# A change to a kernel

A Trainium2 kernel in Tile. Each change is traced through the code before it is run; then its result is given, and at the end why.

## The inputs

From the reference program:

~~~python
D_MODEL = 1024
BATCH = 1
SEQ = 256
DEPTH = 1
D_MIX = D_MODEL
HG_WIDTH = D_MIX // 2
HG_DK = 128
HG_DV = 128
HG_HEADS = HG_WIDTH // HG_DV
HG_CHUNK = 64
NSA_WIDTH = D_MIX - HG_WIDTH
NSA_DH = 64
NSA_HEADS = NSA_WIDTH // NSA_DH
NSA_KV_HEADS = 2
NSA_GROUP = NSA_HEADS // NSA_KV_HEADS
CMP_LEN = 32
CMP_STRIDE = 16
SLC_LEN = 64
SLC_TOPK = 16
WIN = 512
Q_BLOCK = 128
PLE_DIM = 256
PEER_HEADS = 8
PEER_NKEYS = 128
PEER_N = PEER_NKEYS * PEER_NKEYS
PEER_DKEY = 256
PEER_TOPK = 16
PEER_TOKEN_BLOCK = 128
EPS = 1e-6
KV_WIDTH = NSA_KV_HEADS * NSA_DH
SPLIT_SIZES = (HG_WIDTH, HG_WIDTH, HG_WIDTH, HG_WIDTH, NSA_WIDTH,
               KV_WIDTH, KV_WIDTH, KV_WIDTH, KV_WIDTH, KV_WIDTH, KV_WIDTH, 3 * NSA_HEADS)
SPLIT_POINTS = tuple(int(v) for v in np.cumsum(SPLIT_SIZES)[:-1])
D_IN = int(sum(SPLIT_SIZES))
DEPTH_2 = 2
GRID_W = 64
CTX_LEN = 256
N_MIXERS = 4
HEAD_DIM = 64
ROPE_THETA = 10000.0
NA_HEADS = 16
NA_WIN_H = 8
NA_WIN_W = 16
GQA_HEADS = 16
SWA_HEADS = 16
def setup_inputs(seed=0):
    out = dict(first_inputs(seed))
    for name, value in second_inputs(seed + 1).items():
        if name != "x":
            out[name + "_2"] = value
    return out
def setup_inputs(seed=0):
    import zlib
    import numpy as np
    out = dict(_drawn_inputs(seed))
    spreads = {}
    factors = {'hg_lb_logits': 5.987,
     'hg_out_norm': 4.235,
     'nsa_q_norm': 3.884,
     'nsa_k_norm': 4.191,
     'cmp_pe': 2.918,
     'nsa_out_norm': 3.095,
     'ffn_norm': 2.823,
     'ple_gate_norm': 8.0,
     'ada_b_2': 3.045,
     'norm_mix_2': 8.0,
     'norm_ffn_2': 8.0,
     'norm_final_2': 2.718,
     'na_rpb_2': 8.0,
     'gqa_q_gain_2': 8.0,
     'gqa_k_gain_2': 8.0}
    for name, (base, spread) in spreads.items():
        noise = np.random.default_rng([zlib.crc32(name.encode()), seed]).standard_normal(out[name].shape)
        drawn = base * np.exp(spread * noise) if base else spread * noise
        out[name] = __import__('jax').numpy.asarray(drawn.astype(out[name].dtype))
    for name, factor in factors.items():
        out[name] = (out[name] * factor).astype(out[name].dtype)
    return out
~~~

## The kernel

This version passes the check below. Parts that the changes do not touch are left out, as marked.

~~~python
import math
from contextlib import ExitStack, contextmanager
import numpy as np
import concourse.bass as bass
import concourse.tile as tile
from concourse import mybir
from concourse._compat import with_exitstack
import concourse._compat as _compat
def _warn_once_fixed(msg, *args, **kwargs):
    kwargs.pop("level", None)
    pass
_compat.warn_once_per_call_stack = _warn_once_fixed
# ... lines 13 to 18 left out
FT = mybir.dt.float32
FR = mybir.dt.float32r
# ... lines 21 to 24 left out
OP = mybir.AluOpType
AX = mybir.AxisListType
PSUM = bass.MemoryType.PSUM
T = 256
D = 1024
KT = 8
EPS = 1e-6
BIG = 1e30
NADA = 32
AEV = 1
EARLY = 110
# ... lines 36 to 42 stand in the diff
E1 = 3
H1 = 3
S1 = 3
S2 = 0
C1 = 1
C2 = 2
ADA_BUFS = 4
HID = 2816
FTL = HID // 128
(G_MIX, G_FFN, G_PLE, G_NM0, G_NM1, G_NF0, G_NF1) = range(7)
class K:
# ... lines 54 to 61 stand in the diff
            kw["reuse_waits"] = "tile"
        return ctx.enter_context(self.tc.tile_pool(name=name, bufs=bufs, **kw))
    def uid(self, s):
        self.n += 1
        return f"{s}_{self.n}"
    def t(self, pool, shape, dt, tag, bufs=None):
        kw = {} if bufs is None else {"bufs": bufs}
        return pool.tile(shape, dt, name=self.uid(tag), tag=tag, **kw)
# ... lines 70 to 74 left out
    def dump(self, name, ap, dst=None):
        if name in self.dbg:
            o = self.dbg[name]
            self.nc.sync.dma_start(o if dst is None else dst(o), ap)
    def wload(self, src, shape=None, sub=None):
        nc = self.nc
        n = 1024 if shape is None else int(np.prod(shape))
        raw = self.t(self.wraw, [128, 1024], FT, "wraw")
        view = raw[:, :n]
        if shape is not None:
            names = " ".join("abc"[:len(shape)])
            view = view.rearrange(f"p ({names}) -> p {names}", **dict(zip("abc", shape)))
        nc.sync.dma_start(view, src)
        hi = self.t(self.whi, [128, 1024], FR, "whi")
        lo = self.t(self.wlo, [128, 1024], FR, "wlo")
        nc.scalar.activation(hi[:, :n], raw[:, :n], AF.Copy)
        (sub or nc.vector).tensor_sub(lo[:, :n], raw[:, :n], hi[:, :n].bitcast(FT))
        return hi, lo
    def psum(self, ctx, **banks):
        self.banks = banks
        self.pp = self.pool(ctx, self.uid("psum"), 1, PSUM)
        self.turn = dict(rot=0, acc=0)
    def bank(self, tag):
        return self.t(self.pp, [128, 512], FT, tag, self.banks[tag])
    def turns(self, tag, of):
        if tag in self.banks:
            return self.bank(tag)
        self.turn[tag] += 1
        return self.bank(of[self.turn[tag] % 2])
    def rot(self):
        return self.turns("rot", ("s", "pj"))
    def acc(self):
        return self.turns("acc", ("pt", "po"))
    def mm3(self, ps, a, b, first, last):
        mm = self.nc.tensor.matmul
        mm(ps, a[0], b[0], start=first, stop=False)
        mm(ps, a[0], b[1], start=False, stop=False)
        mm(ps, a[1], b[0], start=False, stop=last)
    def stat_cols(self, w, c0, x, N, ps, m=128):
        hi, lo = self.wunit(w, c0)
        self.stat_unit(hi, lo, x, N, ps)
# ... lines 116 to 130 stand in the diff
            if u < len(units) - tail:
                for k, a, b in ks:
                    for x, ps in zip(xs, pss):
                        self.mm3(ps[:, :n], x(k), (a, b), k == 0, k == kt - 1)
            else:
                held += ks
            if self.every and u % self.every == self.every - 1:
                self.ada_step()
        for i, (x, ps) in enumerate(zip(xs, pss)):
            for k, a, b in held:
                self.mm3(ps[:, :n], x(k), (a, b), k == 0, k == kt - 1)
            if done:
# ... lines 143 to 149 stand in the diff
        n = groups * width
        if groups == 1:
            nc.scalar.activation(sq[:, :n], src, AF.Square, accum_out=ss[:, 0:1])
        else:
            nc.scalar.activation(sq[:, :n], src, AF.Square)
            nc.vector.reduce_sum(ss[:, :groups], sq[:, :n].rearrange("p (g w) -> p g w", g=groups), axis=AX.X)
        ms = self.t(self.small, [128, 32], FT, "st")
# ... lines 157 to 163 stand in the diff
        nc = self.nc
        xn = []
        for h in hs:
            y = self.t(self.tmp, [128, 1024], FT, "xn", bufs=2)
            r = self.rstd(h[:], junk=y)
# ... lines 169 to 175 stand in the diff
                    nc.tensor.transpose(ps[:, j * 256 + i * 128:j * 256 + i * 128 + 128],
                                        xn[i][:, k * 128:(k + 1) * 128], self.ident[:])
            for j in range(2):
                k = 2 * k2 + j
                p = ps[:, j * 256:(j + 1) * 256]
                hi, lo = x[0][:, k, off:off + 256], x[1][:, k, off:off + 256]
                if shift is None:
                    nc.scalar.activation(hi, p, AF.Copy, scale=gain[:, k:k + 1])
                    nc.vector.scalar_tensor_tensor(lo, p, gain[:, k:k + 1], hi.bitcast(FT),
                                                   op0=OP.mult, op1=OP.subtract)
                else:
                    if k % 8 in NORM_ACT:
                        nc.scalar.activation(p, p, AF.Identity, scale=gain[:, k:k + 1], bias=shift[:, k:k + 1])
                    else:
                        nc.vector.tensor_scalar(p, p, gain[:, k:k + 1], shift[:, k:k + 1], op0=OP.mult, op1=OP.add)
                    nc.scalar.activation(hi, p, AF.Copy)
                    nc.vector.tensor_sub(lo, p, hi.bitcast(FT))
    def bcast_row(self, pool, src, n, tag, bufs=None):
        t = self.t(pool, [128, n], FT, tag, bufs)
        self.nc.sync.dma_start(t[:], bass.AP(tensor=src.tensor, offset=src.offset, ap=[[0, 128], [1, n]]))
        return t
    def mixer(self):
        nc, d, tc = self.nc, self.d, self.tc
        with ExitStack() as ctx:
# ... lines 200 to 203 left out
            W = self.pool(ctx, "mixw", 1)
# ... lines 205 to 215 left out
            xs = [lambda k, i=i: (x[0][:, k, i * 128:(i + 1) * 128], x[1][:, k, i * 128:(i + 1) * 128])
# ... lines 217 to 238 left out
            kv2, gates = [], []
# ... lines 240 to 277 left out
            key = self.t(P, [128, 4, T], FT, "key")
# ... lines 279 to 314 left out
            for k2 in range(KT // 2):
# ... lines 316 to 320 left out
                hi = mT[0][:, 2 * k2:2 * k2 + 2].rearrange("p a b -> p (a b)")
                lo = mT[1][:, 2 * k2:2 * k2 + 2].rearrange("p a b -> p (a b)")
                nc.scalar.activation(hi, ps[:], AF.Copy)
                nc.vector.tensor_sub(lo, ps[:], hi.bitcast(FT))
            xs = [lambda k, i=i: (mT[0][:, k, i * 128:(i + 1) * 128], mT[1][:, k, i * 128:(i + 1) * 128])
# ... lines 326 to 336 left out
    def hgrn(self, P, W, cbm, forget, key, query, logf, vi, sg, mixed):
        nc = self.nc
        G = self.t(P, [128, 4, T], FT, "G")
        ones = self.t(P, [128, 1], FT, "ones")
# ... lines 341 to 362 left out
        q1, k1, q_in, k_in = ex
# ... lines 364 to 379 left out
        for c in range(3):
            pr, b = divmod(c, 2)
            rows = slice(b * 64, b * 64 + 64)
# ... lines 383 to 394 left out
        for pr in range(2):
            self.ada_step(H1)
            po = self.rot()
            for h in range(4):
                o = po[:, h * 128:h * 128 + 128]
                nc.tensor.matmul(o, aT[:, pr, h], vi[pr][:, h * 128:h * 128 + 128], start=(h == 0), stop=False,
                                 skip_group_check=True)
                for b in range(2):
# ... lines 403 to 405 left out
                    nc.tensor.matmul(po[b * 64:b * 64 + 64, h * 128:h * 128 + 128],
                                     q_in[:, h, c * 64:c * 64 + 64], S[c][:, h, :], start=False, stop=(h == 3),
                                     skip_group_check=True)
# ... lines 409 to 416 left out
    def nsa(self, P, W, kg, dm, cdm, cw1, cw2, cpe, kcg, nsn, qn, kv1, kv2, gates, mixed):
        nc = self.nc
        ident = self.ident
# ... lines 420 to 429 left out
        KTl = self.t(P, [128, 2, T], FT, "KTl")
# ... lines 431 to 437 left out
        ps = self.bank("nsa")
# ... lines 439 to 443 left out
        ps = self.bank("nsa")
# ... lines 445 to 448 left out
        st = self.t(P, [128, 2, 2, 128], FT, "cst")
        for g in range(2):
            for par in range(2):
                src = ps[g * 64:g * 64 + 64].rearrange("p (k t b) -> p k t b", k=2, b=2)[:, :, :, par]
# ... lines 453 to 456 left out
        for kind in range(2):
            ph = self.bank("nsa")
            for j in range(16):
                src = st[:, kind, :, j:j + 8 * 14 + 1:8]
# ... lines 461 to 466 left out
            pb = self.t(self.small, [128, 32], FT, "st")
# ... lines 468 to 490 left out
        pt = self.bank("nsa")
        nc.tensor.transpose(pt[:, :15], kcn[:15].rearrange("p g d -> p (g d)"), ident[:15, :15])
        nc.vector.tensor_copy(kcT[:, :15], pt[:, :15])
        for i in range(2):
            nk = (i + 1) * 128
# ... lines 496 to 549 left out
            po = self.bank("nsa")
            for h in range(8):
# ... lines 552 to 561 left out
                PT = self.t(W, [128, 4, 128], FT, "PT", bufs=2)
# ... lines 563 to 586 left out
    def peer(self):
        nc, d = self.nc, self.d
        with ExitStack() as ctx:
# ... lines 590 to 597 left out
            def u_tile():
# ... lines 599 to 602 left out
                hi, lo = self.wload(d["uT"][e], sub=nc.gpsimd if POOL_U[0] <= e < POOL_U[1] and e % 5 else None)
# ... lines 604 to 612 left out
            with ExitStack() as cx:
                Q = self.pool(cx, "topk", 1)
# ... lines 615 to 690 left out
            for t0 in range(0, T, 4):
                A = self.t(P, [128, 4, 128], FT, "A", bufs=2)
# ... lines 693 to 703 left out
                pv = ps[:].rearrange("p (t e) -> p t e", t=4)
# ... lines 705 to 716 left out
            for e in range(128):
# ... lines 718 to 725 left out
                hi, lo = self.wload(d["v"][:, e])
# ... lines 727 to 740 left out
        for layer in range(2):
# ... lines 742 to 763 left out
        for _ in range(n):
# ... lines 765 to 775 left out
        ps = self.bank("ada" if "ada" in self.banks else "po")
# ... lines 777 to 783 left out
    def mod(self, layer, stream, j):
        m = self.mcol[:, layer, stream]
        return m[:, 8 + 24 * j:16 + 24 * j], m[:, 24 * j:24 * j + 8]
    def gate_row(self, pool, layer, stream, j, tag):
        return self.bcast_row(pool, self.md2[layer, stream, 2048 + 3072 * j:3072 + 3072 * j], 1024, tag)
    def ple(self):
        nc, d = self.nc, self.d
        with ExitStack() as ctx:
# ... lines 792 to 798 left out
            xs = self.rows(self.x, 2)
            pxs = self.rows(px, 2)
            for n in range(2):
                pp = [self.bank("po") for _ in range(2)]
                self.move_cols(d["ple_proj"], n * 512, 512, pxs, pp, kt=2)
                pg = [self.bank("pt") for _ in range(2)]
                self.move_cols(d["ple_gate_w"], n * 512, 512, xs, pg, tail=TAIL * n)
                for i in range(2):
                    s = self.t(P, [128, 512], FT, "sig", bufs=2)
# ... lines 808 to 813 left out
    def rows(self, x, n, off=0):
        return [lambda k, i=i: (x[0][:, k, off + i * 128:off + i * 128 + 128],
                                x[1][:, k, off + i * 128:off + i * 128 + 128]) for i in range(n)]
    def residual(self, pool, w, kt, rows, streams, gates, banks, then):
        nc = self.nc
        hs = [h for t, _ in streams for h in t]
        for n in range(2):
            pss = [self.bank(b) for b in banks[n]]
            def done(i):
                y = self.t(pool, [128, 512], FT, "resid", bufs=2)
                nc.vector.tensor_mul(y[:], pss[i][:], gates[i // 2][:, n * 512:n * 512 + 512])
                hh = hs[i][:, n * 512:n * 512 + 512]
                nc.vector.tensor_add(hh, hh, y[:])
                if n and i % 2:
# ... lines 828 to 834 stand in the diff
        w_in, w_out = d["ffn_w_in"][layer], d["ffn_w_out"][layer]
        x = self.x
        with ExitStack() as ctx:
# ... lines 838 to 852 stand in the diff
                    hi, lo = self.wunit(w_in, units[len(pss)])
                    self.stat_unit(hi, lo, x, N, ps[:, :N])
                    pss.append(ps)
                pa, pg = pss[2 * f:2 * f + 2]
                a = self.t(P, [128, 512], FT, "act", bufs=2)
                nc.scalar.activation(a[:, :N], pa[:, :N], AF.Silu)
                nc.vector.tensor_mul(a[:, :N], a[:, :N], pg[:, :N])
                nc.scalar.activation(H[0][:, f], a[:, :N], AF.Copy)
                nc.vector.tensor_sub(H[1][:, f], a[:, :N], H[0][:, f].bitcast(FT))
            rows = [r for _, s in streams for r in self.rows(H, 2, 256 * s)]
            gates = [self.gate_row(P, layer, s, 1, f"gate{s}") for _, s in streams]
            self.residual(P, w_out, FTL, rows, streams, gates, [("pt", "po") * len(streams)] * 2, then)
    def split(self, hi, lo, ps, scale=None):
        nc = self.nc
        if scale is None:
            nc.scalar.activation(hi, ps, AF.Copy)
            nc.vector.tensor_sub(lo, ps, hi.bitcast(FT))
# ... lines 870 to 903 stand in the diff
        x = self.x
        with ExitStack() as ctx:
            P = self.pool(ctx, "na", 1)
            oT = (self.t(P, [128, KT, 512], FR, "oThi"), self.t(P, [128, KT, 512], FR, "oTlo"))
            with ExitStack() as cx:
                X = self.pool(cx, "nax", 1)
                V = (self.t(X, [128, 4, D], FR, "Vhi"), self.t(X, [128, 4, D], FR, "Vlo"))
                def values(s, n, bank):
                    pss = [self.bank(bank) for _ in range(2)]
                    self.move_cols(w, 2048 + n * 512, 512, self.rows(x, 2, 256 * s), pss)
                    c = slice(n * 512, n * 512 + 512)
                    for i in range(2):
                        self.split(V[0][:, 2 * s + i, c], V[1][:, 2 * s + i, c], pss[i][:])
                with self.priority(self.early):
                    self.norm_t(self.hc, x, 256, *self.mod(0, 1, 0), bank="s")
                values(1, 0, "pj")
                self.ple()
                values(1, 1, "s")
                self.norm_t(self.h, x, 0, *self.mod(0, 0, 0), bank="pt")
# ... lines 923 to 961 stand in the diff
        with ExitStack() as ctx:
            P = self.pool(ctx, "gqa", 1)
            oT = (self.t(P, [128, KT, T], FR, "oThi"), self.t(P, [128, KT, T], FR, "oTlo"))
# ... lines 965 to 975 stand in the diff
                nc.sync.dma_start(rope[:], d["rope"])
                gr = [self.bcast_row(A, d["gqa_gain"][j], 64, f"gain{j}") for j in range(4)]
                tab = self.t(A, [128, 2, 2, 2, 64], FT, "tab")
                for j in range(2):
# ... lines 980 to 998 stand in the diff
                for i in range(4):
                    self.split(V[0][:, i], V[1][:, i], pss[i][:, 256:])
                    r = self.rstd(pss[i][:, :256], 4, 64)
                    y = self.t(A, [128, 256], FT, f"kn{i}")
                    y3 = y[:].rearrange("p (h w) -> p h w", h=4)
                    nc.vector.tensor_tensor(y3, pss[i][:, :256].rearrange("p (h w) -> p h w", h=4),
                                            r[:, :4].unsqueeze(2).to_broadcast([128, 4, 64]), op=OP.mult)
                    if i < 2:
                        nc.vector.tensor_tensor(y3, y3, gr[2][:].unsqueeze(1).to_broadcast([128, 4, 64]), op=OP.mult)
                    else:
                        a, b = rotate(y3, None, 4, 1, i - 2)
                        nc.vector.tensor_add(y[:], a[:, :256], b[:, :256])
                    kn.append(y)
                for m in range(2):
                    ps = self.bank("pt")
# ... lines 1014 to 1055 stand in the diff
        with ExitStack() as ctx:
            P = self.pool(ctx, "fin", 1)
            nf = self.bcast_row(P, d["norm_final"], 1024, "nf")
            for i in range(2):
                o = self.t(P, [128, D], FT, "o", bufs=2)
                r = self.rstd(self.h[i][:], junk=o)
                nc.vector.scalar_tensor_tensor(o[:], self.h[i][:], r[:, 0:1], nf[:], op0=OP.mult, op1=OP.mult)
                nc.sync.dma_start(self.out[0, i * 128:(i + 1) * 128], o[:])
    def setup(self):
# ... lines 1065 to 1069 left out
        self.small = self.pool(ctx, "small", 8)
        self.h = []
        for i in range(2):
            h = self.t(self.consts, [128, D], FT, f"h{i}")
            nc.sync.dma_start(h[:], d["x"][i * 128:(i + 1) * 128])
            self.h.append(h)
        self.ident = self.t(self.consts, [128, 128], FT, "ident")
        nc.sync.dma_start(self.ident[:], d["ident"])
        dram = self.pool(ctx, "dram", 1, bass.MemoryType.DRAM)
        self.md = self.t(dram, [2, 2, 6 * D], FT, "md")
# ... lines 1080 to 1104 left out
def layouts(inp):
    a = {k: np.asarray(v) for k, v in inp.items()}
    f = np.float32
    C = np.ascontiguousarray
# ... lines 1109 to 1118 left out
    kn = a["nsa_k_norm"][0]
# ... lines 1120 to 1136 left out
    o["dm"], o["cdm"] = dm, cdm.reshape(128, 2, 2, 128)
    o["cw1"] = C(a["cmp_w1"][0].reshape(2, 16, 128, 64).transpose(2, 0, 1, 3))
    o["cw2"] = C(a["cmp_w2"][0].transpose(1, 0, 2))
    o["wq"] = a["peer_wq"][0]
    o["keysT"] = C(a["peer_keys"][0].reshape(16, 128, 128).transpose(2, 0, 1))
    o["uT"] = C(a["peer_u"][0].reshape(128, 128, 8, 128).transpose(1, 3, 2, 0)).reshape(128, 128, 1024)
    o["v"] = a["peer_v"][0].reshape(128, 128, 1024)
    o["iota"] = np.broadcast_to(np.arange(128, dtype=f), (128, 128)).copy()
    o["pT"] = C(a["p"][0, 0].T.reshape(2, 128, T).transpose(1, 0, 2))
    o["ple_proj"], o["ple_gate_w"] = a["ple_proj"][0], a["ple_gate_w"][0]
    o["ctx"] = a["ctx_2"][0]
    o["cc"] = C(np.stack([a["c_2"][0], a["c_ctx_2"]], 1).reshape(8, 128, 2).transpose(1, 0, 2))
    o["ada_w"] = a["ada_w_2"]
    o["ada_b"] = a["ada_b_2"].reshape(2, 48, 128)
    o["ffn_w_in"], o["ffn_w_out"] = a["ffn_w_in_2"], a["ffn_w_out_2"]
    o["na_w_qkv"], o["na_w_o"] = a["na_w_qkv_2"][0], a["na_w_o_2"][0]
    o["gqa_w_qkv"], o["gqa_w_o"] = a["gqa_w_qkv_2"][0], a["gqa_w_o_2"][0]
    o["norm_final"] = a["norm_final_2"]
    qr, qc = np.arange(256)[:, None] // 64, np.arange(256)[:, None] % 64
    kr, kc = np.arange(256)[None] // 64, np.arange(256)[None] % 64
    start = np.clip(qc - 8, 0, 48)
# ... lines 1158 to 1164 stand in the diff
    rope = np.zeros((T, 2, 2, 2, 16), f)
    for x, pos in enumerate((tt // 64, tt % 64)):
        ang = pos.astype(f)[:, None] * inv
        for y in range(2):
            rope[:, 0, x, y] = np.cos(ang)
            rope[:, 1, x, y] = np.sin(ang) * (-1 if y == 0 else 1)
    o["rope"] = C(rope.reshape(2, 128, 2, 64).transpose(1, 0, 2, 3))
    sw = lambda v: C(v.reshape(2, 2, 16)[:, ::-1]).reshape(64)
    gq, gk = a["gqa_q_gain_2"][0], a["gqa_k_gain_2"][0]
    o["gqa_gain"] = np.stack([gq, sw(gq), gk, sw(gk)])
    o["cpe"] = C(a["cmp_pe"][0].reshape(2, 16, 128).transpose(2, 0, 1))
    return o
@with_exitstack
def build(ctx, tc, d, out, dbg=None, stage=99):
    K(ctx, tc, d, out, dbg or {}).run(stage)
# ... lines 1180 to 1193 left out
~~~

## The check

Each version is built for the chip and then run in the instruction-level simulator with its race detector on. The run must end, and the outputs must be finite and agree with the reference within bounds. A version can fail by a data race, a semaphore race, a deadlock, NaN or inf, wrong values, a read of memory that it has not written, or a refusal by the build. The simulator fills memory that was never written with NaN and refuses most reads of bytes that still belong to an earlier tile. Tile gives a tile its slot at its first write; tiles of one tag take their slots in the order in which the code first writes them, while other ready work may be reordered; a deadlock over slots is found when the kernel is built. The race detector takes semaphore waits and drains, with what follows from them, as order. Queue order serves between TensorE's matmuls and transposes, except in the row-tile case below; on another engine it does not order a compute instruction's write after an earlier compute instruction's read, whatever the distance. It also counts as data races, when nothing orders them, two engines on one PSUM bank and 32-partition quadrant, reads included; two matmuls from different row tiles of one tiling mode into one bank and quadrant; and two Pool instructions in which different Q7 cores both read or both write the same 16 partitions, the cores being counted from each operand's start partition. A wait on an engine's compute instruction covers its earlier compute instructions. Most reads of SBUF or PSUM bytes last written under another tensor's name are refused, padding included.

## Change 1, to the kernel above

~~~diff
--- before.py
+++ after.py
@@ -36,7 +36,26 @@
 POOL_U = (32, 64)
 NORM_ACT = (1, 4, 6)
 TAIL = 3
-SUBS = "vvv"
+DGE = "p"
+OLO = "p"
+DGB = 2
+LAG_N = (3, 2)
+LAG_G = (3, 3)
+PB_N = 4
+PROJ = 6
+TWICE = "a"
+WIDE = 6
+SC_N = "va"
+SC_G = "va"
+PB_G = 4
+AHEAD = 2
+SUB_Q = ("v", "v")
+SUB_KV = ("vp", "pv")
+TURN = (3, 5)
+ROPE = "vpv"
+ROPE_Q = ("vpv", "vpv")
+ROPE_Z = "vv"
+SUBS = "pvv"
 SQRT = "sqrt_and_others"
 NA_O = ("pj pj s s".split(), "pt pt po po".split())
 GQA_O = ("pj pj".split(), "s s".split())
@@ -54,8 +73,11 @@
     def __init__(self, ctx, tc, d, out, dbg):
         self.ctx, self.tc, self.nc, self.d, self.out, self.dbg = ctx, tc, tc.nc, d, out, dbg
         self.n = 0
+        self.subs = [self.nc.gpsimd if c == "p" else self.nc.vector for c in SUBS]
         self.every = 0
         self.ada_keep = 48 - NADA
+    def eng(self, c):
+        return self.nc.gpsimd if c == "p" else self.nc.vector
     def pool(self, ctx, name, bufs, space=None):
         kw = {} if space is None else {"space": space}
         if space is None:
@@ -116,15 +138,19 @@
     def wunit(self, w, c0, sub=None):
         return self.wload(w[:, c0:c0 + 128].rearrange("(k p) n -> p k n", p=128), (KT, 128), sub)
     def stat_unit(self, hi, lo, x, N, ps):
+        self.stat_units([(hi, lo)], x, 0, N, [ps])
+    def stat_units(self, ws, x, c0, N, pss):
         for k in range(KT):
             s = slice(k * 128, k * 128 + 128)
-            self.mm3(ps, (hi[:, s], lo[:, s]), (x[0][:, k, :N], x[1][:, k, :N]), k == 0, k == KT - 1)
-    def move_cols(self, w, c0, n, xs, pss, kt=KT, tail=0, preload=None, done=None):
+            for (hi, lo), ps in zip(ws, pss):
+                self.mm3(ps, (hi[:, s], lo[:, s]), (x[0][:, k, c0:c0 + N], x[1][:, k, c0:c0 + N]), k == 0, k == KT - 1)
+    def move_cols(self, w, c0, n, xs, pss, kt=KT, tail=0, preload=None, done=None, subs="v"):
         step = 2 if n > 256 else 4
         units = [(k0, min(step, kt - k0)) for k0 in range(0, kt, step)]
         held = []
         for u, (k0, kk) in enumerate(units):
-            hi, lo = self.wload(w[k0 * 128:(k0 + kk) * 128, c0:c0 + n].rearrange("(k p) n -> p k n", p=128), (kk, n))
+            hi, lo = self.wload(w[k0 * 128:(k0 + kk) * 128, c0:c0 + n].rearrange("(k p) n -> p k n", p=128), (kk, n),
+                                self.eng(subs[u % len(subs)]))
             if u == 0 and preload:
                 self.preload(preload)
             ks = [(k0 + j, hi[:, j * n:j * n + n], lo[:, j * n:j * n + n]) for j in range(kk)]
@@ -143,7 +169,7 @@
                 done(i)
     def preload(self, name):
         self.tc.keep_in_program_order(self.nc.scalar.preload_act_table_set(name))
-    def rstd(self, src, groups=1, width=D, junk=None):
+    def rstd(self, src, groups=1, width=D, junk=None, keep=None):
         nc = self.nc
         sq = self.t(self.tmp, [128, 1024], FT, "sq") if junk is None else junk
         ss = self.t(self.small, [128, 32], FT, "st")
@@ -157,7 +183,7 @@
         nc.vector.tensor_scalar(ms[:, :groups], ss[:, :groups], 1.0 / width, EPS, op0=OP.mult, op1=OP.add)
         sd = self.t(self.small, [128, 32], FT, "st")
         nc.scalar.activation(sd[:, :groups], ms[:, :groups], AF.Sqrt)
-        r = self.t(self.small, [128, 32], FT, "st")
+        r = self.t(self.small, [128, 32], FT, "st") if keep is None else keep
         nc.vector.reciprocal(r[:, :groups], sd[:, :groups])
         return r
     def norm_t(self, hs, x, off, gain, shift=None, bank=None):
@@ -169,7 +195,7 @@
             nc.vector.tensor_scalar(y[:], h[:], r[:, 0:1], None, op0=OP.mult)
             xn.append(y)
         for k2 in range(KT // 2):
-            ps = self.bank(bank) if bank else self.rot()
+            ps = self.acc() if bank == "acc" else self.bank(bank) if bank else self.rot()
             for j in range(2):
                 k = 2 * k2 + j
                 for i in range(2):
@@ -828,7 +854,14 @@
                     then(*streams[i // 2])
             self.move_cols(w, n * 512, 512, rows, pss, kt=kt, tail=TAIL * n, preload=SQRT if n else None, done=done)
     def norm_mod(self, layer, j):
-        return lambda hs, s: self.norm_t(hs, self.x, 256 * s, *self.mod(layer, s, j))
+        return lambda hs, s: self.norm_t(hs, self.x, 256 * s, *self.mod(layer, s, j), bank=None if s else "acc")
+    def ffn_start(self, layer):
+        w_in = self.d["ffn_w_in"][layer]
+        self.ws = [self.wunit(w_in, c, sub) for c, sub in zip((0, HID, 128), self.subs)]
+        self.wps = [self.rot() for _ in self.ws]
+    def ffn_first(self, s):
+        c = slice(256 * s, 256 * s + 256)
+        self.stat_units(self.ws, self.x, 256 * s, 256, [ps[:, c] for ps in self.wps])
     def ffn(self, layer, streams, then):
         nc, d = self.nc, self.d
         N = 256 * len(streams)
@@ -838,15 +871,8 @@
             P = self.pool(ctx, f"ffnh{layer}", 1)
             H = (self.t(P, [128, FTL, N], FR, "Hhi"), self.t(P, [128, FTL, N], FR, "Hlo"))
             units = [c for f in range(FTL) for c in (f * 128, HID + f * 128)]
-            pss = []
-            subs = [nc.gpsimd if c == "p" else nc.vector for c in SUBS]
-            first = 3 if len(streams) > 1 else 0
-            ws = [self.wunit(w_in, c, sub) for c, sub in zip(units[:first], subs)]
-            pss = [self.rot() for _ in range(first)]
-            for _, s in streams if first else ():
-                c = slice(256 * s, 256 * s + 256)
-                for (hi, lo), ps in zip(ws, pss):
-                    self.stat_unit(hi, lo, (x[0][:, :, c], x[1][:, :, c]), 256, ps[:, c])
+            self.ffn_first(0)
+            pss = self.wps
             for f in range(FTL):
                 while len(pss) < 2 * f + 2:
                     ps = self.rot()
@@ -870,34 +896,84 @@
         else:
             nc.scalar.activation(hi, ps, AF.Copy, scale=scale)
             nc.vector.scalar_tensor_tensor(lo, ps, scale, hi.bitcast(FT), op0=OP.mult, op1=OP.subtract)
-    def heads(self, pool, q, k, v, out, nk, bias=None):
+    def stack(self, x, ps, scale=None):
+        nc = self.nc
+        for b in range(2):
+            r, o = slice(64 * b, 64 * b + 64), slice(64 - 64 * b, 128 - 64 * b)
+            if scale is None:
+                nc.scalar.activation(x[b][r], ps[r], AF.Copy)
+                nc.vector.tensor_sub(x[b][o], ps[r], x[b][r].bitcast(FT))
+            else:
+                nc.scalar.activation(x[b][r], ps[r], AF.Copy, scale=scale)
+                nc.vector.scalar_tensor_tensor(x[b][o], ps[r], scale, x[b][r].bitcast(FT),
+                                               op0=OP.mult, op1=OP.subtract)
+    def twice(self, x, lo, ps):
+        nc = self.nc
+        for b in range(2):
+            r, o = slice(64 * b, 64 * b + 64), slice(64 - 64 * b, 128 - 64 * b)
+            nc.scalar.activation(x[b][r], ps[r], AF.Copy)
+            if TWICE == "p":
+                nc.gpsimd.tensor_copy(x[b][o], x[b][r])
+            elif TWICE == "a":
+                nc.scalar.activation(x[b][o], ps[r], AF.Copy)
+            else:
+                nc.sync.dma_start(x[b][o], x[b][r])
+            nc.vector.tensor_sub(lo[r], ps[r], x[b][r].bitcast(FT))
+    def heads(self, pool, group, q, k, v, out, nk, first, last, bias=None, wide=False, scale=SC_N, pb=PB_N, ones=None, lag=LAG_N):
         nc = self.nc
         nkt = nk // 128
-        PT = (self.t(pool, [128, 4, T], FR, "PTh", bufs=2), self.t(pool, [128, 4, T], FR, "PTl", bufs=2))
-        for i in range(2):
+        PT, p_, dg = [], {}, []
+        def scores(i):
             s = slice(i * 128, i * 128 + 128)
-            ps = self.bank("s")
-            self.mm3(ps[:, :nk], (q[0][:, s], q[1][:, s]), k, True, True)
+            ps = self.rot() if wide else self.bank("s")
+            (q0, q1), (k0, k1) = q(), k()
+            nc.tensor.matmul(ps[:, :nk], q0[:, s], k0, start=True, stop=False)
+            nc.tensor.matmul(ps[:, :nk], q1[:, s], k1, start=False, stop=True)
             if bias is not None:
-                nc.vector.tensor_add(ps[:, :256], ps[:, :256], bias[:, i])
+                nc.vector.tensor_add(ps[:, :256], ps[:, :256], bias()[:, i])
             st = self.t(self.small, [128, 32], FT, "st")
             nc.vector.tensor_reduce(st[:, 0:1], ps[:, :nk], AX.X, OP.max, negate=True)
-            p = self.t(pool, [128, 512], FT, "P", bufs=4)
+            p = p_[i] = self.t(pool, [128, 512], FT, "P", bufs=pb)
             nc.scalar.activation(p[:, :nk], ps[:, :nk], AF.Exp, bias=st[:, 0:1], accum_out=st[:, 1:2])
             nc.vector.reciprocal(st[:, 2:3], st[:, 1:2])
-            if i:
+            if ones is not None:
+                if not i:
+                    dg.append(self.t(pool, [128, 2, 128], FT, "dg", bufs=DGB))
+                self.eng(DGE).tensor_scalar(dg[0][:, i], self.ident[:], st[:, 2:3], None, op0=OP.mult)
+            elif scale[i] == "a":
                 nc.scalar.activation(p[:, :nk], p[:, :nk], AF.Copy, scale=st[:, 2:3])
             else:
                 nc.vector.tensor_scalar(p[:, :nk], p[:, :nk], st[:, 2:3], None, op0=OP.mult)
+        def turn(i):
+            s = slice(i * 128, i * 128 + 128)
+            p = p_[i]
+            if not PT:
+                PT.extend(self.t(pool, [128, 4, T], FR, tag, bufs=2) for tag in ("PTh", "PTl"))
             pt = self.bank("pt")
             for kt in range(nkt):
                 nc.tensor.transpose(pt[:, kt * 128:kt * 128 + 128], p[:, kt * 128:kt * 128 + 128], self.ident[:])
             v3 = pt[:, :nk].rearrange("p (k q) -> p k q", k=nkt)
             self.split(PT[0][:, :nkt, s], PT[1][:, :nkt, s], v3)
-        po = self.bank("po")
-        for kt in range(nkt):
-            self.mm3(po[:64, :T], v(kt), (PT[0][:, kt], PT[1][:, kt]), kt == 0, kt == nkt - 1)
-        self.split(out[0], out[1], po[:64, :T])
+        def values():
+            if first:
+                group.append(self.bank("po"))
+            for kt in range(nkt):
+                self.mm3(out(group[-1]), v(kt), (PT[0][:, kt], PT[1][:, kt]), first and kt == 0,
+                         bool(last) and kt == nkt - 1)
+            if ones is not None:
+                for i in range(2):
+                    c = 256 + 128 * i
+                    nc.tensor.matmul(group[-1][:64, c:c + 128], ones[:], dg[0][:, i],
+                                     start=True, stop=True, skip_group_check=True)
+            if last:
+                last(group.pop())
+        return [(0, lambda: scores(0)), (lag[0], lambda: turn(0)), (1, lambda: scores(1)),
+                (1 + lag[0], lambda: turn(1)), (1 + lag[0] + lag[1], values)]
+    def interleave(self, heads, others):
+        todo = [(at, -1, j, f) for j, (at, f) in enumerate(others)]
+        todo += [(2 * n + at, n, j, f) for n, parts in enumerate(heads) for j, (at, f) in enumerate(parts)]
+        for _, _, _, f in sorted(todo, key=lambda x: x[:3]):
+            f()
     def na(self):
         nc, d = self.nc, self.d
         w = d["na_w_qkv"]
@@ -923,39 +999,61 @@
                 values(0, 0, "po")
                 values(0, 1, "pt")
                 A = self.pool(cx, "naa", 1)
-                for p in range(8):
-                    Q = (self.t(A, [128, 512], FR, "Qh", bufs=2), self.t(A, [128, 512], FR, "Ql", bufs=2))
-                    Kt = (self.t(A, [128, 512], FR, "Kh", bufs=2), self.t(A, [128, 512], FR, "Kl", bufs=2))
+                parts, group = {}, []
+                def project(p):
+                    Q = [self.t(A, [128, 512], FR, f"Q{b}", bufs=2) for b in range(2)]
+                    Kt = [self.t(A, [128, 512], FR, f"K{b}", bufs=2) for b in range(2)]
+                    Kl = self.t(A, [128, 512], FR, "Kl", bufs=2)
                     ps = self.bank("pj")
                     self.stat_cols(w, p * 128, x, 512, ps[:])
-                    self.split(Q[0][:], Q[1][:], ps[:], 0.125)
+                    self.stack(Q, ps, 0.125)
                     ps = self.bank("pj")
                     self.stat_cols(w, 1024 + p * 128, x, 512, ps[:])
-                    self.split(Kt[0][:], Kt[1][:], ps[:])
-                    for b in range(2):
-                        h = 2 * p + b
-                        r = slice(64 * b, 64 * b + 64)
-                        c = slice(64 * h, 64 * h + 64)
-                        bias = self.t(A, [128, 2, 256], FT, "bias", bufs=2)
-                        nc.sync.dma_start(bias[:], d["na_bias"][h])
-                        self.heads(A, (Q[0][r, :256], Q[1][r, :256]), (Kt[0][r], Kt[1][r]),
-                                   lambda kt: (V[0][:, kt, c], V[1][:, kt, c]),
-                                   (oT[0][r, p, :256], oT[1][r, p, :256]), 512, bias)
-                        self.heads(A, (Q[0][r, 256:], Q[1][r, 256:]), (Kt[0][r, 256:], Kt[1][r, 256:]),
-                                   lambda kt: (V[0][:, 2 + kt, c], V[1][:, 2 + kt, c]),
-                                   (oT[0][r, p, 256:], oT[1][r, p, 256:]), 256)
+                    self.twice(Kt, Kl, ps)
+                    bias = self.t(self.ntmp, [128, 1024], FT, "xn", bufs=2)[:].rearrange("p (b i k) -> p b i k", b=2, i=2)
+                    nc.sync.dma_start(bias, d["na_bias"][p])
+                    parts[p] = Q, Kt, Kl, bias
+                def head(p, b, s):
+                    h = 2 * p + b
+                    r = slice(64 * b, 64 * b + 64)
+                    c = slice(64 * h, 64 * h + 64)
+                    j, n = slice(256 * s, 256 * s + 256), slice(256 * s, 512)
+                    get = lambda: parts[p]
+                    def done(po):
+                        self.split(oT[0][r, p, j], oT[1][r, p, j], po[:64, :T])
+                    return self.heads(A, group, lambda: (get()[0][b][:, j], get()[0][b][r, j]),
+                                      lambda: (get()[1][b][:, n], get()[2][r, n]),
+                                      lambda kt: (V[0][:, 2 * s + kt, c], V[1][:, 2 * s + kt, c]),
+                                      lambda po: po[:64, :T], 512 - 256 * s,
+                                      True, done, None if s else lambda: get()[3][:, b])
+                self.interleave([head(p, b, s) for p in range(8) for b in range(2) for s in range(2)],
+                                [(max(8 * p - PROJ, 0), lambda p=p: project(p)) for p in range(8)])
             R = self.pool(ctx, "nar", 1)
             streams = [(self.hc, 1), (self.h, 0)]
             gates = [self.gate_row(R, 0, s, 0, f"g1{s}") for _, s in streams]
-            self.residual(R, d["na_w_o"], KT, self.rows(oT, 2, 256) + self.rows(oT, 2), streams, gates, NA_O,
-                          self.norm_mod(0, 1))
+            norm = self.norm_mod(0, 1)
+            def then(hs, s):
+                if s == 0:
+                    self.ffn_start(0)
+                    self.ffn_first(1)
+                norm(hs, s)
+            self.residual(R, d["na_w_o"], KT, self.rows(oT, 2, 256) + self.rows(oT, 2), streams, gates, NA_O, then)
         for i in range(2):
             self.dump("h4_0", self.h[i][:], lambda o: o[i * 128:(i + 1) * 128])
             self.dump("hc4", self.hc[i][:], lambda o: o[i * 128:(i + 1) * 128])
-        self.ffn(0, streams, self.norm_mod(1, 0))
+        norm = self.norm_mod(1, 0)
+        def then(hs, s):
+            if s == 0:
+                self.kv = self.gqa_kv(1, "pj")
+            norm(hs, s)
+        self.ffn(0, streams, then)
         for i in range(2):
             self.dump("h5_0", self.h[i][:], lambda o: o[i * 128:(i + 1) * 128])
             self.dump("hc", self.hc[i][:], lambda o: o[i * 128:(i + 1) * 128])
+    def gqa_kv(self, s, bank):
+        pss = [self.bank(bank) for _ in range(2)]
+        self.move_cols(self.d["gqa_w_qkv"], 1024, 512, self.rows(self.x, 2, 256 * s), pss, subs=SUB_KV[s])
+        return pss
     def gqa(self):
         nc, d = self.nc, self.d
         w = d["gqa_w_qkv"]
@@ -965,11 +1063,7 @@
             x = self.x
             with ExitStack() as cx:
                 self.tmp = self.ntmp
-                kv = []
-                for s, bank in ((1, "pj"), (0, "s")):
-                    pss = [self.bank(bank) for _ in range(2)]
-                    self.move_cols(w, 1024, 512, self.rows(x, 2, 256 * s), pss)
-                    kv += pss
+                kv = self.kv + self.gqa_kv(0, "s")
                 self.tmp = self.pool(cx, "gqat2", 1)
                 A = self.pool(cx, "gqaa", 1)
                 rope = self.t(A, [128, 2, 2, 64], FT, "rope")
@@ -980,19 +1074,20 @@
                     for cs in range(2):
                         nc.vector.tensor_tensor(tab[:, j, :, cs], rope[:, :, cs],
                                                 gr[2 * j + cs][:].unsqueeze(1).to_broadcast([128, 2, 64]), op=OP.mult)
-                def rotate(y, out, n, j, i):
+                def rotate(y, out, n, j, i, on=ROPE):
                     t2 = self.t(A, [128, 512], FT, "rt", bufs=2)
-                    nc.vector.tensor_tensor(t2[:, :n * 64].rearrange("p (h w) -> p h w", h=n), y,
+                    self.eng(on[0]).tensor_tensor(t2[:, :n * 64].rearrange("p (h w) -> p h w", h=n), y,
                                             tab[:, j, i, 0].unsqueeze(1).to_broadcast([128, n, 64]), op=OP.mult)
                     t3 = self.t(A, [128, 512], FT, "rt2", bufs=2)
                     y5 = y.rearrange("p h (a b c) -> p h a b c", a=2, b=2)
                     o5 = t3[:, :n * 64].rearrange("p (h a b c) -> p h a b c", h=n, a=2, b=2)
                     s4 = tab[:, j, i, 1].rearrange("p (a b c) -> p a b c", a=2, b=2)
                     for b in range(2):
-                        nc.vector.tensor_tensor(o5[:, :, :, b], y5[:, :, :, 1 - b],
+                        self.eng(on[1 + b]).tensor_tensor(o5[:, :, :, b], y5[:, :, :, 1 - b],
                                                 s4[:, :, b].unsqueeze(1).to_broadcast([128, n, 2, 16]), op=OP.mult)
                     return t2, t3
-                KTt = (self.t(A, [128, 2, 512], FR, "KTh"), self.t(A, [128, 2, 512], FR, "KTl"))
+                KTt = [self.t(A, [128, 2, 512], FR, f"KT{g}") for g in range(2)]
+                KTl = self.t(A, [128, 2, 512], FR, "KTl")
                 V = (self.t(A, [128, 4, 256], FR, "Vhi"), self.t(A, [128, 4, 256], FR, "Vlo"))
                 pss = kv
                 kn = []
@@ -1014,42 +1109,63 @@
                     for i in range(4):
                         nc.tensor.transpose(ps[:, i * 128:i * 128 + 128], kn[i][:, m * 128:m * 128 + 128],
                                             self.ident[:])
-                    self.split(KTt[0][:, m], KTt[1][:, m], ps[:])
-                Q = (self.t(A, [128, 2, 4, T], FR, "Qh"), self.t(A, [128, 2, 4, T], FR, "Ql"))
-                for m in range(2):
-                    pss = [self.bank("pj") for _ in range(2)]
-                    self.move_cols(w, m * 512, 512, self.rows(x, 2), pss)
-                    for i in range(2):
-                        r = self.rstd(pss[i][:], 8, 64)
-                        y = self.t(A, [128, 512], FT, "qy", bufs=2)
-                        y3 = y[:].rearrange("p (h w) -> p h w", h=8)
-                        nc.vector.tensor_tensor(y3, pss[i][:].rearrange("p (h w) -> p h w", h=8),
-                                                r[:, :8].unsqueeze(2).to_broadcast([128, 8, 64]), op=OP.mult)
-                        a, b = rotate(y3, None, 8, 0, i)
-                        z = self.t(A, [128, 512], FT, "qz", bufs=2)
-                        for g in range(2):
-                            nc.vector.tensor_add(
-                                z[:].rearrange("p (r g w) -> p g r w", r=4, g=2)[:, g],
-                                a[:, g * 256:g * 256 + 256].rearrange("p (r w) -> p r w", r=4),
-                                b[:, g * 256:g * 256 + 256].rearrange("p (r w) -> p r w", r=4))
-                        ps = self.bank("pt")
-                        for r_ in range(4):
-                            nc.tensor.transpose(ps[:, r_ * 128:r_ * 128 + 128], z[:, r_ * 128:r_ * 128 + 128],
-                                                self.ident[:])
-                        s = slice(i * 128, i * 128 + 128)
-                        self.split(Q[0][:, m, :, s], Q[1][:, m, :, s], ps[:].rearrange("p (r t) -> p r t", r=4), 0.125)
-                for h in range(16):
+                    self.twice([k[:, m] for k in KTt], KTl[:, m], ps)
+                Q = [self.t(A, [128, 2, 4, T], FR, f"Q{g}") for g in range(2)]
+                def queries(m, bank):
+                    pss = [self.bank(bank) for _ in range(2)]
+                    self.move_cols(w, m * 512, 512, self.rows(x, 2), pss, subs=SUB_Q[m])
+                    return pss
+                def turned(m, i, src, r):
+                    y = self.t(A, [128, 512], FT, "qy", bufs=2)
+                    y3 = y[:].rearrange("p (h w) -> p h w", h=8)
+                    nc.vector.tensor_tensor(y3, src[:].rearrange("p (h w) -> p h w", h=8),
+                                            r[:, :8].unsqueeze(2).to_broadcast([128, 8, 64]), op=OP.mult)
+                    a, b = rotate(y3, None, 8, 0, i, ROPE_Q[m])
+                    z = y
+                    for g in range(2):
+                        self.eng(ROPE_Z[m]).tensor_add(
+                            z[:].rearrange("p (r g w) -> p g r w", r=4, g=2)[:, g],
+                            a[:, g * 256:g * 256 + 256].rearrange("p (r w) -> p r w", r=4),
+                            b[:, g * 256:g * 256 + 256].rearrange("p (r w) -> p r w", r=4))
+                    ps = self.bank("pt")
+                    for r_ in range(4):
+                        nc.tensor.transpose(ps[:, r_ * 128:r_ * 128 + 128], z[:, r_ * 128:r_ * 128 + 128],
+                                            self.ident[:])
+                    s = slice(i * 128, i * 128 + 128)
+                    self.stack([q[:, m, :, s] for q in Q], ps[:].rearrange("p (r t) -> p r t", r=4), 0.125)
+                def head(h):
                     m, g, r_ = h // 8, (h // 4) % 2, h % 4
                     rows = slice(64 * g, 64 * g + 64)
+                    ro = slice(64 * (h % 2), 64 * (h % 2) + 64)
                     c = slice((h // 4) * 64, (h // 4) * 64 + 64)
-                    ro = slice(64 * (h % 2), 64 * (h % 2) + 64)
-                    self.heads(A, (Q[0][rows, m, r_], Q[1][rows, m, r_]), (KTt[0][rows, m], KTt[1][rows, m]),
+                    def done(po):
+                        y = self.t(A, [128, T], FT, f"kn{h // 2 % 4}")
+                        nc.scalar.activation(y[ro], po[:64, T:], AF.Copy)
+                        nc.vector.tensor_mul(y[ro], y[ro], po[:64, :T])
+                        nc.scalar.activation(oT[0][ro, h // 2], y[ro], AF.Copy)
+                        self.eng(OLO).tensor_sub(oT[1][ro, h // 2], y[ro], oT[0][ro, h // 2].bitcast(FT))
+                    return self.heads(A, group, lambda: (Q[g][:, m, r_], Q[g][rows, m, r_]), lambda: (KTt[g][:, m], KTl[rows, m]),
                                lambda kt: (V[0][:, kt, c], V[1][:, kt, c]),
-                               (oT[0][ro, h // 2], oT[1][ro, h // 2]), 512)
+                               lambda po: po[:64, :T], 512, True, done, wide=h >= WIDE, scale=SC_G, pb=PB_G,
+                               ones=ones, lag=LAG_G)
+                later, group = {}, []
+                ones = self.t(A, [128, 64], FT, "ones")
+                nc.vector.memset(ones[:], 1.0)
+                def project():
+                    later["q"] = queries(1, "pj")
+                    later["r"] = [self.rstd(ps[:], 8, 64, keep=self.t(A, [128, 32], FT, f"r{i}"))
+                                  for i, ps in enumerate(later["q"])]
+                self.interleave([head(h) for h in range(16)],
+                                [(2 * AHEAD, project)]
+                                + [(2 * h, lambda i=i: turned(1, i, later["q"][i], later["r"][i])) for i, h in enumerate(TURN)])
             R = self.pool(ctx, "gqar", 1)
             gates = [self.gate_row(R, 1, 0, 0, "g1")]
             self.tmp = self.ntmp
-            self.residual(R, d["gqa_w_o"], KT, self.rows(oT, 2), [(self.h, 0)], gates, GQA_O, self.norm_mod(1, 1))
+            norm = self.norm_mod(1, 1)
+            def then(hs, s):
+                self.ffn_start(1)
+                norm(hs, s)
+            self.residual(R, d["gqa_w_o"], KT, self.rows(oT, 2), [(self.h, 0)], gates, GQA_O, then)
         for i in range(2):
             self.dump("h4_1", self.h[i][:], lambda o: o[i * 128:(i + 1) * 128])
         self.ffn(1, [(self.h, 0)], lambda *_: None)
@@ -1158,7 +1274,7 @@
     inside = (kc >= start) & (kc < start + 16)
     pad = np.concatenate([a["na_rpb_2"][0].reshape(16, -1), np.full((16, 1), -BIG, f)], 1)
     at = np.where(inside, (kr - qr + 7) * 31 + np.clip(kc - qc + 15, 0, 30), 15 * 31)
-    o["na_bias"] = C(pad[:, at].reshape(16, 2, 128, 256).transpose(0, 2, 1, 3))
+    o["na_bias"] = C(pad[:, at].reshape(8, 2, 2, 128, 256).transpose(0, 3, 1, 2, 4))
     half = 32
     inv = (f(1.0) / (f(10000.0) ** (np.arange(0, half, 2, dtype=f) / f(half)))).astype(f)
     tt = np.arange(T)
~~~

### Trace

1. The hunks in the diff's order:
 - Constants: engine letters, lags and buffer counts. SUBS becomes "pvv".
 - `__init__`, `eng`: engine pickers.
 - `stat_units`, `move_cols`: several units interleaved over k, and a choice of engine for the lo part (tags wraw, whi, wlo).
 - `rstd(keep=)`, `norm_t(bank="acc")`: the destination of r, and banks pt/po.
 - `norm_mod`, `ffn_start`, `ffn_first`, `ffn`: the first three units and banks move ahead of the norm.
 - `stack`, `twice`: [128, 512] tiles whose halves hold hi/lo or hi/hi.
 - `heads`, `interleave`: five closures per head; tags P, PTh, PTl, dg; banks s/pj, pt, po.
 - `na`: tags Q0, Q1, K0, K1, Kl; bias in tag xn; new `then` functions.
 - `gqa_kv`, `gqa`: KT0, KT1, KTl, Q0, Q1, `queries`, `turned`, `head`, `project`, r0, r1, ones, kn tags.
 - `layouts`: na_bias becomes (8, 128, 2, 2, 256).

2. `stack` and `twice` arithmetic. For b=0, Q0 rows 0-63 hold hi and rows 64-127 hold lo. K0 holds hi in both halves. `matmul(q0, k0)` over 128 rows gives hi·hi + lo·hi. `q1 = Q0[0:64]` against `Kl[0:64]` gives hi·lo. For b=1, hi sits in 64-127 and lo in 0-63, and `r` picks 64-127 for both q1 and Kl. All three products of `mm3` are present. Each vector op has one PSUM input, and with TWICE="a" the copy is a ScalarE read of PSUM, which is legal. Every partition of the tiles read in `na` is written.

3. Bias. `pad[:, at]` is (16, 256, 256). Reshaping to (8, 2, 2, 128, 256) and transposing (0,3,1,2,4) gives p, partition, b, i, k. The tile view "p (b i k)" with 2·2·256 = 1024 matches, and `get()[3][:, b]` then `[:, i]` picks [128, 256]. The values agree.

4. Do the closures in `na` run before their inputs exist? `project(p)` sits at max(8p−6, 0). Pair p's heads are n = 4p..4p+3, starting at 2n = 8p. Trip p=0: project at 0 with key −1 sorts before scores at 0. p=1: project at 2, heads from 8. p=7: project at 50, heads from 56. `parts[p]` is filled first each time. Tags have bufs=2. Project(2) at 10 rewrites pair 0's slots, whose last scores(1) is at 2·3+1 = 7, so the slots are free. The bias slot follows the same counts.

5. P and PT. P is first written at ticks 2n and 2n+1 and read at +3, so at most four are live, equal to PB_N. PT is first written at 2n+3 and last read at 2n+6 in `na`, and at 2n+7 in `gqa`. Head n+2 writes at 2n+7, and the sort on n places values(n) before it. Two slots serve.

6. `ffn_start(0)` is called when s == 0, which is the second stream in `[(self.hc, 1), (self.h, 0)]`. By then norm for s=1 has written x columns 256-511, so `ffn_first(1)` reads written data. `ffn(0)` calls `ffn_first(0)` after the norm of h. Start on columns 0-255 clears bits of a bank whose other half has already finished, and nothing is added there again. Per the Trainium skill's page on PSUM, first_mm clears bits and leaves the data, so that half survives. The units (0, HID, 128) match units[:3], and `pss` begins with three banks as before.

7. Does dg with DGB=2 close a cycle? dg(n) is written at 2n and read at 2n+7, while dg(n+2) wants a slot at 2n+4. Its Pool write waits for values(n). values(n) needs turn(1) of head n: the transposes of P (unscaled here), a pt bank and the split on ScalarE and VectorE, plus dg(n), already written. None of these needs dg(n+2). The Pool `tensor_sub` in `done` frees a kn slot, not the po bank. So no edge returns to the waiting write, and other ready work may pass it. No certain deadlock follows.

8. The ones matmuls. `group[-1][:64, 256:512]` receives the row sum of diag(1/sum), broadcast over 64 output partitions and laid along queries. They come after the value group has finished in columns 0-255, so the cleared bits cost nothing. `done` copies po[:64, 256:] to SBUF and multiplies by po[:64, :256], a single PSUM input. The orientation fits.

9. `gqa` queries: who writes Q[g][:, 0]? The removed block ran `for m in range(2)`, with `move_cols(w, m * 512, ...)` and a split into `Q[..][:, m, :, s]` for m=0 and m=1. In the new text the only writer of Q is `self.stack([q[:, m, :, s] for q in Q], ...)` inside `turned`. Its callers are searched next.

10. `turned` is called only in `lambda i=i: turned(1, i, later["q"][i], later["r"][i])`, for i=0 at tick 6 and i=1 at tick 10. `queries` is called only as `queries(1, "pj")` inside `project`, at tick 4. Could the missing call stand in an unseen line? The hunk header says +1109,63, and the printed context and added lines count to 63, ending with `self.ffn(1, ...)`. Nothing is left out between `Q =` and `self.interleave`. No call with m=0 exists.

11. Following head 0: m = 0//8 = 0, g = 0, r_ = 0. At tick 0 `scores(0)` issues `matmul(ps[:, :512], Q[0][:, 0, 0, 0:128], KT0[:, 0], start=True)`. Neither Q[0] nor that region has any earlier write under its name; the tile's first write is at tick 6, and it covers index m=1 only. The Q0 and Q1 tags of `na` belonged to another pool and other tiles, so their leftover bytes give no licence. Head 4 (g=1) reads Q[1][:, 0, 0] likewise. Heads 0-7 all read index 0, which is never written. Heads 8-15 start at tick 16, after both turned(1, ·), and are sound.

12. Remaining: `project` uses the pj banks at tick 4, and heads with h ≥ 6 use `rot` from tick 12, after the last turned at 10, so pj is free. `z = y` overwrites y only after rotate has read it. kv from `gqa_kv(1, "pj")` is issued after x columns 256-511 are normed. The `gqa` space total cannot be formed from the printed lines.

13. Weighing: steps 2 to 8 leave nothing certain. Step 11 is certain on every schedule: the first attention head of `gqa` reads a query tile that nothing has written. Whether it shows as a refused read or as the NaN fill, the cause is unwritten memory. The forecast is a read of memory never written.

Verdict before the run: it reads memory that it has not written, or goes out of bounds (chance of passing: 3 in 100).

### Result

The version read memory that it had not written, or went out of bounds.

~~~text
RuntimeError: Attempt to read data for sbuf tensor Q0_2963_16971 (id: 2343) accessed memory that's potentially conflicting with
  - Hlo_2593_14420 (line 91, id: 2036)
~~~

## Trying a fix

Step 11 found this fault. `Q0_2963_16971` (id 2343) has a later count than `Hlo_2593_14420` (id 2036), the `ffn(0)` tile, so it is the query tile of `gqa`, refused over leftover bytes. The repair must supply `queries` and `turned` for m=0 before head 0.

~~~diff
--- before.py
+++ after.py
@@ -1134,4 +1134,7 @@
                     s = slice(i * 128, i * 128 + 128)
                     self.stack([q[:, m, :, s] for q in Q], ps[:].rearrange("p (r t) -> p r t", r=4), 0.125)
+                pss = queries(0, "pj")
+                for i in range(2):
+                    turned(0, i, pss[i], self.rstd(pss[i][:], 8, 64))
                 def head(h):
                     m, g, r_ = h // 8, (h // 4) % 2, h % 4
~~~

Both halves of the m=0 queries now reach Q0 and Q1, on all partitions, before any score of heads 0 to 7. The pj banks are claimed after the printed readers of kv, and released before `project` claims them; each `rstd` takes four of the eight st slots. No new tile tag adds space. The risk left is a second fault in the heads of `gqa`, such as the Pool work on dg and oT, which the refused read hid. Chance of passing: 88 in 100.

The patched version passed the check.

The pass confirms that the missing m = 0 projection was the fault and that nothing behind it fails the check; the patched version was not run on a chip. The patch cures the fault and takes back no part of the change. The first half's queries are issued ahead of the interleaved schedule. Closures in the second list of `self.interleave`, at tick 0, would by the code serve as well (not run), since their key −1 sorts before the heads.

## Why change 1 failed

The rule that decides the case is that most reads of bytes still belonging to an earlier tile are refused, this one included. It comes from the check and the message. The message does not name the reading instruction; likely it is head 0's first score matmul. Before the change, `for m in range(2)` stood in front of the heads and filled both indices of Q. A chip would be harmed too, by the code alone (not run): queries of eight heads are never computed, so their scores would come from unrelated bytes.

The trace in hindsight. The forecast was right. Steps 9 to 11 decided it, and they hold, as does the count of 63 lines in step 10 on recount (13 context, 50 added). Step 13 left open whether a refusal or the NaN fill would show; the message settles it as a refusal. The patched version keeps the stacked operands, dg, ones and early ffn units, and so supports steps 2 to 8 in the simulator only, as parts of one whole that passed. Step 12 could not form the space total from the printed lines; the build of both versions settles that it fits.

To carry over. When a loop over the halves of a tile is turned into functions called from a schedule, list every call with its index and match it against every index the readers use. A definition that takes `m` writes nothing for an `m` that is never passed.
